# HGRN2 decay attention: the even-position diagonal computed from an elementwise product and a column sum with a ones matrix, with the first key growth moved into the projection generator

A Trainium2 kernel in Tile, reviewed for correctness before it was run.

## The reference

~~~python
import math
import jax
import jax.numpy as jnp
from jax import lax
import numpy as np
D_MODEL = 1024
BATCH = 1
SEQ = 256
DEPTH = 4
N_MIXERS = 3
N_A = (DEPTH + 2) // N_MIXERS
N_B = (DEPTH + 1) // N_MIXERS
N_C = DEPTH // N_MIXERS
DA_HEADS = 8
DA_HEAD_DIM = 64
DA_QK = 2 * DA_HEADS * DA_HEAD_DIM
DA_V = DA_HEADS * 2 * DA_HEAD_DIM
HG_EXPAND = 128
HG_HEADS = D_MODEL // HG_EXPAND
HG_KDIM = HG_EXPAND
HG_VDIM = D_MODEL // HG_HEADS
HG_FDIM = HG_HEADS * HG_KDIM
HG_CHUNK = 64
SW_Q_HEADS = 16
SW_KV_HEADS = 2
SW_HEAD_DIM = 64
SW_GROUP = SW_Q_HEADS // SW_KV_HEADS
SW_WINDOW = 128
SW_IN = SW_Q_HEADS * SW_HEAD_DIM + 2 * SW_KV_HEADS * SW_HEAD_DIM
N_BUCKETS = 32
MAX_DISTANCE = 128
N_BIAS_HEADS = 16
BLOCK = 128
D_FF = 4 * D_MODEL
PLE_DIM = 256
ALPHA = (2 * DEPTH) ** 0.25
BETA = (8 * DEPTH) ** -0.25
LN_EPS = 1e-5
RMS_EPS = 1e-6
kernel_name = "hybrid_diffattn_hgrn2_swa_sink_trunk"
def layer_norm(x, g, b):
    x32 = x.astype(jnp.float32)
    mu = jnp.mean(x32, axis=-1, keepdims=True)
    var = jnp.mean(jnp.square(x32 - mu), axis=-1, keepdims=True)
    y = (x32 - mu) * lax.rsqrt(var + LN_EPS) * g.astype(jnp.float32) + b.astype(jnp.float32)
    return y.astype(x.dtype)
def rms_norm(x, g):
    x32 = x.astype(jnp.float32)
    y = x32 * lax.rsqrt(jnp.mean(jnp.square(x32), axis=-1, keepdims=True) + RMS_EPS)
    return (y * g.astype(jnp.float32)).astype(x.dtype)
def t5_bucket(rel):
    n = jnp.maximum(rel, 0)
    max_exact = N_BUCKETS // 2
    nf = jnp.maximum(n, 1).astype(jnp.float32)
    large = max_exact + (jnp.log(nf / max_exact) / math.log(MAX_DISTANCE / max_exact)
                         * (N_BUCKETS - max_exact)).astype(jnp.int32)
    large = jnp.minimum(large, N_BUCKETS - 1)
    return jnp.where(n < max_exact, n, large)
def diff_attention(h, w_in, lam, subln, w_out, rel_bias, layer_idx):
    B, S, _ = h.shape
    H, d = DA_HEADS, DA_HEAD_DIM
    q, k, v = jnp.split(h @ w_in, [DA_QK, 2 * DA_QK], axis=-1)
    q = q.reshape(B, S, 2 * H, d).transpose(0, 2, 1, 3) * (d ** -0.5)
    k = k.reshape(B, S, 2 * H, d).transpose(0, 2, 1, 3)
    v = v.reshape(B, S, H, 2 * d).transpose(0, 2, 1, 3)
    lam_init = 0.8 - 0.6 * math.exp(-0.3 * layer_idx)
    lam32 = lam.astype(jnp.float32)
    lam_full = jnp.exp(jnp.sum(lam32[0] * lam32[1])) - jnp.exp(jnp.sum(lam32[2] * lam32[3])) + lam_init
    pos = jnp.arange(S, dtype=jnp.int32)
    outs = []
    for blk in range(S // BLOCK):
        qs = blk * BLOCK
        ke = qs + BLOCK
        s = jnp.einsum('bmqd,bmkd->bmqk', q[:, :, qs:ke], k[:, :, :ke]).astype(jnp.float32)
        rel = pos[qs:ke, None] - pos[None, :ke]
        bias = rel_bias[t5_bucket(rel)].astype(jnp.float32).transpose(2, 0, 1)
        s = jnp.where(rel >= 0, s + bias, -jnp.inf)
        a = jax.nn.softmax(s, axis=-1).reshape(B, H, 2, BLOCK, ke)
        a = a[:, :, 0] - lam_full * a[:, :, 1]
        outs.append(jnp.einsum('bhqk,bhkv->bhqv', a.astype(v.dtype), v[:, :, :ke]))
    o = jnp.concatenate(outs, axis=2)
    o = rms_norm(o, subln) * (1.0 - lam_init)
    o = o.transpose(0, 2, 1, 3).reshape(B, S, DA_V)
    return o @ w_out
def hgrn2(h, w_in, gnorm, w_out, lower_bound):
    B, S, _ = h.shape
    H, dk, dv, C = HG_HEADS, HG_KDIM, HG_VDIM, HG_CHUNK
    q, f, i, g = jnp.split(h @ w_in, 4, axis=-1)
    q = jax.nn.silu(q.astype(jnp.float32))
    lb = lower_bound.astype(jnp.float32)
    f = lb + (1.0 - lb) * jax.nn.sigmoid(f.astype(jnp.float32))
    logf = jnp.log(f)
    kin = 1.0 - f
    def to_chunks(t, dim):
        return t.reshape(B, S // C, C, H, dim).transpose(1, 0, 3, 2, 4)
    qc, kc, gc = to_chunks(q, dk), to_chunks(kin, dk), to_chunks(logf, dk)
    vc = to_chunks(i.astype(jnp.float32), dv)
    causal = jnp.tril(jnp.ones((C, C), dtype=bool))
    def step(state, inp):
        q_, k_, v_, g_ = inp
        G = jnp.cumsum(g_, axis=2)
        G_last = G[:, :, -1:, :]
        o_inter = jnp.einsum('bhtk,bhkv->bhtv', q_ * jnp.exp(G), state)
        diff = G[:, :, :, None, :] - G[:, :, None, :, :]
        decay = jnp.exp(jnp.where(causal[:, :, None], diff, -jnp.inf))
        A = jnp.einsum('bhtk,bhsk,bhtsk->bhts', q_, k_, decay)
        o = o_inter + jnp.einsum('bhts,bhsv->bhtv', A, v_)
        new_state = (jnp.exp(G_last[:, :, 0, :])[..., None] * state
                     + jnp.einsum('bhsk,bhsv->bhkv', k_ * jnp.exp(G_last - G), v_))
        return new_state, o
    s0 = jnp.zeros((B, H, dk, dv), jnp.float32)
    _, o = lax.scan(step, s0, (qc, kc, vc, gc))
    o = o.transpose(1, 0, 3, 2, 4).reshape(B, S, H, dv)
    o = rms_norm(o, gnorm) * jax.nn.silu(g.astype(jnp.float32).reshape(B, S, H, dv))
    o = o.reshape(B, S, H * dv).astype(h.dtype)
    return o @ w_out
def swa_sink_attention(h, w_in, sinks, w_out, rel_bias):
    B, S, _ = h.shape
    Hq, Hk, G, d, W = SW_Q_HEADS, SW_KV_HEADS, SW_GROUP, SW_HEAD_DIM, BLOCK
    NB = S // W
    q, k, v = jnp.split(h @ w_in, [Hq * d, Hq * d + Hk * d], axis=-1)
    q = q.reshape(B, NB, W, Hk, G, d) * (d ** -0.5)
    k = k.reshape(B, NB, W, Hk, d)
    v = v.reshape(B, NB, W, Hk, d)
    def prev_block(t):
        return jnp.concatenate([jnp.zeros_like(t[:, :1]), t[:, :-1]], axis=1)
    kb = jnp.concatenate([prev_block(k), k], axis=2)
    vb = jnp.concatenate([prev_block(v), v], axis=2)
    s = jnp.einsum('bnqhgd,bnkhd->bnhgqk', q, kb).astype(jnp.float32)
    qi = jnp.arange(W, dtype=jnp.int32)[:, None]
    kj = jnp.arange(2 * W, dtype=jnp.int32)[None, :]
    rel = qi + W - kj
    bias = rel_bias[t5_bucket(rel)].astype(jnp.float32).transpose(2, 0, 1).reshape(Hk, G, W, 2 * W)
    in_window = (rel >= 0) & (rel < SW_WINDOW)
    key_valid = (jnp.arange(NB, dtype=jnp.int32)[:, None, None] * W + kj[None] - W) >= 0
    mask = in_window[None] & key_valid
    s = jnp.where(mask[None, :, None, None], s + bias, -jnp.inf)
    sink = sinks.astype(jnp.float32).reshape(Hk, G)[None, None, :, :, None, None]
    m = jnp.maximum(jnp.max(s, axis=-1, keepdims=True), sink)
    e = jnp.exp(s - m)
    a = e / (jnp.sum(e, axis=-1, keepdims=True) + jnp.exp(sink - m))
    o = jnp.einsum('bnhgqk,bnkhd->bnqhgd', a.astype(vb.dtype), vb).reshape(B, S, Hq * d)
    return o @ w_out
def setup_inputs(seed: int = 0) -> dict:
    key = jax.random.key(seed)
    ks = jax.random.split(key, 24)
    f32 = jnp.float32
    D = D_MODEL
    def nrm(k, shape, scale):
        return jax.random.normal(k, shape, f32) * scale
    return {
        "x": nrm(ks[0], (BATCH, SEQ, D), 1.0),
        "p": nrm(ks[1], (DEPTH, BATCH, SEQ, PLE_DIM), 1.0),
        "rel_bias": nrm(ks[2], (N_BUCKETS, N_BIAS_HEADS), 0.5),
        "hg_lower_bound": nrm(ks[3], (DEPTH, HG_FDIM), 0.1),
        "da_w_in": nrm(ks[4], (N_A, D, 2 * DA_QK + DA_V), D ** -0.5),
        "da_lambda": nrm(ks[5], (N_A, 4, DA_HEAD_DIM), 0.1),
        "da_subln": 1.0 + nrm(ks[6], (N_A, 2 * DA_HEAD_DIM), 0.02),
        "da_w_out": nrm(ks[7], (N_A, DA_V, D), DA_V ** -0.5 * BETA),
        "hg_w_in": nrm(ks[8], (N_B, D, 2 * HG_FDIM + 2 * D), D ** -0.5),
        "hg_gnorm": 1.0 + nrm(ks[9], (N_B, HG_VDIM), 0.02),
        "hg_w_out": nrm(ks[10], (N_B, D, D), D ** -0.5 * BETA),
        "sw_w_in": nrm(ks[11], (N_C, D, SW_IN), D ** -0.5),
        "sw_sinks": nrm(ks[12], (N_C, SW_Q_HEADS), 0.5),
        "sw_w_out": nrm(ks[13], (N_C, SW_Q_HEADS * SW_HEAD_DIM, D), (SW_Q_HEADS * SW_HEAD_DIM) ** -0.5 * BETA),
        "ln_g": 1.0 + nrm(ks[14], (DEPTH, 2, D), 0.02),
        "ln_b": nrm(ks[15], (DEPTH, 2, D), 0.02),
        "w_up": nrm(ks[16], (DEPTH, D, D_FF), D ** -0.5),
        "w_down": nrm(ks[17], (DEPTH, D_FF, D), D_FF ** -0.5 * BETA),
        "w_ple": nrm(ks[18], (DEPTH, PLE_DIM, D), PLE_DIM ** -0.5 * 0.5),
        "w_ple_gate": nrm(ks[19], (DEPTH, D, D), D ** -0.5),
    }
def reference(x, p, rel_bias, hg_lower_bound, da_w_in, da_lambda, da_subln, da_w_out,
              hg_w_in, hg_gnorm, hg_w_out, sw_w_in, sw_sinks, sw_w_out,
              ln_g, ln_b, w_up, w_down, w_ple, w_ple_gate):
    lb_sm = jax.nn.softmax(hg_lower_bound.astype(jnp.float32), axis=0)
    lb_all = jnp.cumsum(lb_sm, axis=0) - lb_sm[0]
    h = x
    for i in range(DEPTH):
        kind, j = i % N_MIXERS, i // N_MIXERS
        if kind == 0:
            y = diff_attention(h, da_w_in[j], da_lambda[j], da_subln[j], da_w_out[j], rel_bias, i)
        elif kind == 1:
            y = hgrn2(h, hg_w_in[j], hg_gnorm[j], hg_w_out[j], lb_all[i])
        else:
            y = swa_sink_attention(h, sw_w_in[j], sw_sinks[j], sw_w_out[j], rel_bias)
        h = layer_norm(ALPHA * h + y, ln_g[i, 0], ln_b[i, 0])
        u = jnp.square(jax.nn.relu(h @ w_up[i])) @ w_down[i]
        h = layer_norm(ALPHA * h + u, ln_g[i, 1], ln_b[i, 1])
        h = h + jax.nn.sigmoid(h @ w_ple_gate[i]) * (p[i] @ w_ple[i])
    return h
_drawn_inputs = setup_inputs
def setup_inputs(seed=0):
    import zlib
    import numpy as np
    out = dict(_drawn_inputs(seed))
    spreads = {}
    factors = {'hg_lower_bound': 8.0, 'da_subln': 8.0, 'hg_gnorm': 21.524, 'sw_sinks': 8.0}
    for name, (base, spread) in spreads.items():
        noise = np.random.default_rng([zlib.crc32(name.encode()), seed]).standard_normal(out[name].shape)
        drawn = base * np.exp(spread * noise) if base else spread * noise
        out[name] = jnp.asarray(drawn.astype(out[name].dtype))
    for name, factor in factors.items():
        out[name] = (out[name] * factor).astype(out[name].dtype)
    return out
~~~

## The kernel before

This version passed the check below.

Parts that the change does not touch are left out, as marked.

~~~python
import math
import numpy as np
import concourse.bass as bass
from concourse import mybir
from concourse.masks import make_identity
F32 = mybir.dt.float32
F32R = mybir.dt.float32r
BF16 = mybir.dt.bfloat16
U8 = mybir.dt.uint8
AF = mybir.ActivationFunctionType
ALU = mybir.AluOpType
PSUM = bass.MemoryType.PSUM
DRAM = bass.MemoryType.DRAM
P = 128
D = 1024
S = 256
KT = D // P
DEPTH = 4
ALPHA = (2 * DEPTH) ** 0.25
LN_EPS = 1e-5
RMS_EPS = 1e-6
NEG = -1.0e30
UL = 384
LEVELS = [1, 2, 4, 8, 16, 32, 64]
CH = 2048
HC = 1024
WBUF = 8
RBUF = 3
LS, LV, RV = 3, 2, 1
TAIL = 3
WARM = 11
NA = (2, 2, 3, 2)
def backward(ap):
    dims = [list(d) for d in ap.ap]
    step, n = dims[-1]
    dims[-1] = [-step, n]
    return bass.AP(ap.tensor, ap.offset + (n - 1) * step, dims)
class Weights:
    def __init__(self, tiles):
# ... lines 40 to 47 left out
class Trunk:
    def __init__(self, tc, ctx, ins, out):
# ... lines 50 to 59 left out
        self.cp = ec(tc.tile_pool(name="cp", bufs=1))
        self.wp = ec(tc.tile_pool(name="wp", bufs=1))
        self.hp = ec(tc.tile_pool(name="hp", bufs=1))
        self.sp = ec(tc.tile_pool(name="sp", bufs=4))
        self.ps = ec(tc.tile_pool(name="ps", bufs=4, space=PSUM))
        self.dr = ec(tc.tile_pool(name="dr", bufs=1, space=DRAM))
# ... lines 66 to 68 left out
    def mm_ps(self):
        return self.ps.tile([P, 512], F32, name=self.nm("mm"), tag="mm")
    def acc_ps(self):
        return self.ps.tile([P, 512], F32, name=self.nm("acc"), tag="acc")
# ... lines 73 to 75 left out
    def fill(self, us):
        while us > 0.05 and self.queue:
            try:
                us -= next(self.queue[0])
            except StopIteration:
                self.queue.pop(0)
    def fill_to(self, gen):
        while any(g is gen for g in self.queue):
            try:
                next(self.queue[0])
            except StopIteration:
                self.queue.pop(0)
    def fill_all(self):
        while self.queue:
            self.fill_to(self.queue[0])
    def split(self, hi, lo, src):
        return (
            self.nc.scalar.activation(hi, src, AF.Copy),
# ... lines 94 to 97 left out
    def behind(self, r, engine):
        for n, name in reversed(self.marks[engine]):
            if self.wpos > n:
                self.tc.add_manual_dep(
# ... lines 102 to 108 left out
    def raw(self, shape):
        return self.wp.tile(shape, F32, name=self.nm("wr"), tag="wr", bufs=RBUF)
    def preload(self, pieces=1):
        self.ahead.append(self.read_w(pieces))
    def load_w(self, pieces=1, begin=None):
        return self.ahead.pop(0) if self.ahead else self.read_w(pieces, begin)
    def read_w(self, pieces, begin=None):
        nc = self.nc
# ... lines 117 to 128 left out
        for o in range(0, CH, HC):
            for t, tag in zip(tiles, ("wh", "wl")):
                t.append(self.wp.tile([P, HC], F32R, name=self.nm(tag), tag=tag, bufs=WBUF))
            step = min(self.step, CH // pieces)
            for r in range(0, HC, step):
                if begin:
                    load(o + r)
                a, b = self.split(
                    tiles[0][-1][:, r : r + step], tiles[1][-1][:, r : r + step],
                    raw[:, o + r : o + r + step],
# ... lines 139 to 142 left out
    def mm3(self, out, l, r, start, stop):
        mm = self.nc.tensor.matmul
        mm(out, l[0], r[0], start=start, stop=False)
        mm(out, l[0], r[1], start=False, stop=False)
        mm(out, l[1], r[0], start=False, stop=stop)
    def tokmm(self, out, hT, kts, blk, w, offs, start, stop, n=512):
        sl = slice(blk * P, blk * P + P)
        for i, kt in enumerate(kts):
            self.mm3(
                out, [x[:, kt, sl] for x in hT], w.sl(offs[i], n),
# ... lines 153 to 155 left out
    def colmm(self, bank, hT, w, col, width):
        mm = self.nc.tensor.matmul
        ws = [w.sl(kt * width + col, P) for kt in range(KT)]
        for kt, (wh, _) in enumerate(ws):
            mm(bank, wh, hT.both[:, kt].rearrange("p a t -> p (a t)"), start=kt == 0, stop=False)
            yield 0.23
        for kt, (_, wl) in enumerate(ws):
            mm(bank[:, S:], wl, hT[0][:, kt, :], start=False, stop=kt == KT - 1)
            yield 0.12
    def join(self, out, bank, rev=False):
        x = self.wp.tile([P, S], F32, name=self.nm("cr"), tag="cr", bufs=2)
# ... lines 167 to 190 left out
    def first_half(self, evac, pool):
        ps = [self.mm_ps() for _ in range(2)]
        for c in range(2):
            w = self.load_w(4, lambda n: n % 2 or self.load_x(4 * c + n, pool))
            for n in range(4):
                kt = 4 * c + n
                wh, wl = w.sl(512 * n, 512)
                for m, (x, r) in enumerate(((0, wh), (1, wh), (0, wl))):
                    for blk in range(2):
                        self.nc.tensor.matmul(
                            ps[blk], self.hT[x][:, kt, blk * P : blk * P + P], r,
                            start=kt == 0 and m == 0, stop=kt == KT - 1 and m == 2,
# ... lines 203 to 211 left out
    def new_hT(self):
        t = self.hp.tile([P, KT, 2, S], F32R, name=self.nm("hT"), tag="hT", bufs=2)
        return Tokens(t)
    def load_x(self, k, pool):
        xr = pool.tile([P, 2, S], F32, name=self.nm("qk"), tag="qk", bufs=4)
        self.nc.sync.dma_start(xr, self.ins["xT"][:, k : k + 2])
        self.split(self.hT[0][:, k : k + 2], self.hT[1][:, k : k + 2], xr)
    def setup(self):
        nc, cp = self.nc, self.cp
        self.hT = self.new_hT()
        z = self.wp.tile([P, 512], BF16, name="z", tag="cr", bufs=2)
        nc.vector.memset(z, 0.0)
        pz = self.acc_ps()
        for _ in range(WARM):
            nc.tensor.matmul(pz, z[:, :P], z, start=True, stop=True)
        self.ident = cp.tile([P, P], F32, name="ident")
        make_identity(nc, self.ident)
        self.mhalf = cp.tile([P, 4], F32, name="mhalf")
        nc.gpsimd.memset(self.mhalf, -0.5)
    def bias_rows(self, pool):
        nc, cp, ins = self.nc, self.cp, self.ins
        rb = cp.tile([32, 16], F32, name="rb")
        oh = pool.tile([32, UL], F32, name=self.nm("aT"), tag="aT", bufs=6)
        nc.sync.dma_start(rb, ins["rel_bias"])
        nc.sync.dma_start(oh, ins["onehot"])
        mk = pool.tile([16, 2, UL], F32, name=self.nm("e"), tag="e", bufs=2)
        nc.sync.dma_start(mk, ins["bmask"].rearrange("a i -> (a i)").partition_broadcast(16))
        yield
        pu = self.acc_ps()
        nc.tensor.matmul(pu[:16, :UL], rb, oh, start=True, stop=True)
        self.ud = []
        for a in range(2):
            u = pool.tile([16, UL], F32, name=self.nm("aT"), tag="aT", bufs=6)
# ... lines 245 to 247 left out
            d = self.dr.tile([16, UL], F32, name=f"ud{a}")
# ... lines 249 to 251 left out
    def setup3(self):
        self.h = [self.hp.tile([P, D], F32, name=f"h{b}") for b in range(2)]
        for b in range(2):
            self.nc.sync.dma_start(self.h[b], self.ins["x"][b * P : b * P + P, :])
    def bias_tile(self, pool):
        return pool.tile([P, 16, 256], F32, name=self.nm("bt"), tag="bt", bufs=1)
    def load_bias(self, bt, a, lo, hi):
        d = self.ud[a]
        src = bass.AP(d.tensor, d.offset + lo * UL, [[1, P], [UL, hi - lo], [1, 256]])
        self.nc.sync.dma_start(bt[:, lo:hi], src)
    def load_ln(self, i, j):
        g = self.hp.tile([P, D], F32, name=self.nm("lng"), tag="lng", bufs=1)
        b = self.hp.tile([P, D], F32, name=self.nm("lnb"), tag="lnb", bufs=1)
# ... lines 265 to 267 left out
    def rpow(self, out, var, scale, eps):
        nc = self.nc
        n = var.shape[-1]
        t = self.sp.tile([P, n], F32, name=self.nm("rp"), tag=f"rp{n}")
        nc.vector.tensor_scalar(t, var, scale, eps, op0=ALU.mult, op1=ALU.add)
        nc.gpsimd.tensor_tensor(out, t, self.mhalf[:, :n], op=ALU.pow)
    def to_hT(self, src, blk, hT):
        nc = self.nc
        sl = slice(blk * P, blk * P + P)
        for hf in range(2):
            pt = self.mm_ps()
            for j in range(4):
                c = (hf * 4 + j) * P
                nc.tensor.transpose(pt[:, j * P : j * P + P], src[:, c : c + P], self.ident)
            ks = slice(hf * 4, hf * 4 + 4)
            pv = pt.rearrange("p (k t) -> p k t", k=4)
            self.split(hT[0][:, ks, sl], hT[1][:, ks, sl], pv)
    def layer_norm(self, blk, acc, gb):
        nc = self.nc
        h = self.h[blk]
        st = self.sp.tile([P, 2, 6], F32, name=self.nm("bs"), tag="bs")
# ... lines 289 to 292 left out
        mv = self.sp.tile([P, 2], F32, name=self.nm("mv"), tag="mv")
        nc.vector.bn_aggr(mv, st)
        rs = self.sp.tile([P, 1], F32, name=self.nm("rs"), tag="rs")
# ... lines 296 to 306 left out
    def scores(self, qs, ks):
        ps = [[self.acc_ps() for _ in range(2)] for _ in range(2)]
        sc = [
            [[ps[b][m][:, i * (P + P * b) : (i + 1) * (P + P * b)] for b in range(2)]
# ... lines 311 to 313 left out
        for b in range(2):
            for i in range(2):
                for m in range(2):
                    r = slice(64 * m, 64 * m + 64)
                    self.nc.tensor.matmul(
                        sc[i][m][b], qs[i][r, b * P : b * P + P], ks[i][r, 0 : b * P + P],
                        start=True, stop=True,
# ... lines 321 to 352 left out
    def ple(self, i):
# ... lines 354 to 356 left out
        def gen(blk):
            if blk == 0:
                pr = self.raw([P, 2, S])
                nc.sync.dma_start(pr, self.ins["pT"][i])
                for t in ("prh", "prl"):
                    ph.append(
                        self.wp.tile([P, 2, S], F32R, name=self.nm(t), tag=t, bufs=1)
                    )
                self.split(ph[0], ph[1], pr)
                w.append(self.load_w())
            pp = self.hp.tile([P, D], F32, name=self.nm("pp"), tag=f"pp{blk}")
# ... lines 368 to 375 left out
    def ffn(self, i, last):
        nc, tc = self.nc, self.tc
        hT = self.hT
        NJ = 16
        with tc.tile_pool(name=f"fp{i}", bufs=4) as fp:
            pad = fp.tile([P, 96], F32, name=self.nm("pad"), tag="pad", bufs=1)
            nc.gpsimd.memset(pad[:, :1], 0.0)
            us = {}
            def new_u(j):
                us[j] = [
                    fp.tile([P, 2, S], F32R, name=self.nm(t), tag=t, bufs=TAIL + 2)
                    for t in ("uh", "ul")
                ]
            def relu2(ps, n):
                r = fp.tile([P, 512], F32, name=self.nm("r"), tag="r", bufs=2)[:, :n]
# ... lines 391 to 395 left out
            def up_tok(js, blk):
# ... lines 397 to 402 left out
                kn = KT // len(js)
                for c, w in enumerate(wa[js]):
                    yield from self.tokmm(
                        ps[:, :n], hT, range(kn * c, kn * c + kn), blk, w,
# ... lines 407 to 409 left out
                def fin():
                    for i, j in enumerate(js):
                        pt = self.mm_ps()
                        for c in range(2):
                            o = (2 * i + c) * P
                            nc.tensor.transpose(
                                pt[:, c * P : c * P + P], r[:, o : o + P], self.ident
                            )
                        sl = slice(blk * P, blk * P + P)
                        pv = pt[:, :256].rearrange("p (k t) -> p k t", k=2)
                        self.split(us[j][0][:, :, sl], us[j][1][:, :, sl], pv)
                fins.append(fin)
            def up(j):
                r = fp.tile([P, 512], F32, name=self.nm("r"), tag="r", bufs=2)
# ... lines 424 to 427 left out
                new_u(j)
                self.split(us[j][0], us[j][1], r.rearrange("p (k t) -> p k t", k=2))
            fins = []
            na = NA[i]
# ... lines 432 to 443 left out
            self.fill_all()
            acc = [[self.acc_ps() for _ in range(2)] for _ in range(2)]
            def down(j, w, blk, hf):
                yield from self.tokmm(
# ... lines 448 to 487 left out
            for blk in range(2):
# ... lines 489 to 504 left out
                for acc1, (o, n) in pieces:
                    s = slice(o, o + n)
                    sg = fp.tile([P, 512], F32, name=self.nm("sg"), tag="sg", bufs=2)[:, :n]
# ... lines 508 to 517 left out
    def diff_attention(self, i):
# ... lines 519 to 523 left out
        with tc.tile_pool(name=f"ap{i}", bufs=2) as ap:
            hT = self.hT
            v = ap.tile([P, 2, D], F32, name=self.nm("v"), tag="v", bufs=1)
# ... lines 527 to 543 left out
            lamt = ap.tile([P, 4, 64], F32, name=self.nm("lam"), tag="lam", bufs=1)
# ... lines 545 to 547 left out
            sub = ap.tile([P, P], F32, name=self.nm("sub"), tag="sub", bufs=1)
            nc.sync.dma_start(sub, ins["da_subln"][j].partition_broadcast(P))
            ls = ap.tile([P, 2], F32, name=self.nm("ls"), tag="ls", bufs=1)
            lj = ap.tile([P, 64], F32, name=self.nm("lj"), tag="lj", bufs=1)
# ... lines 552 to 557 left out
            nlam = ap.tile([P, 1], F32, name=self.nm("nlam"), tag="nlam", bufs=1)
# ... lines 559 to 562 left out
            def qk_gen(hd):
                def done(c, ps):
                    if c == 0:
                        qks[hd] = ap.tile([P, 2, S], F32, name=self.nm("qk"), tag="qk", bufs=4)
                    self.join(qks[hd][:, c, :], ps, c == 0)
                return self.push(self.col2(hT, done))
            def soft2(hd):
                qk = [qks.pop(hd), qks.pop(hd + 1)]
                sc = self.scores([x[:, 0] for x in qk], [x[:, 1] for x in qk])
                for i in range(2):
                    soft(hd + i, sc[i])
            def soft(hd, sc):
                e = ap.tile([P, 2, 384], F32, name=self.nm("e"), tag="e", bufs=2)
                mx = self.sp.tile([P, 2, 2], F32, name=self.nm("mx"), tag="mx")
                sm = self.sp.tile([P, 2, 2], F32, name=self.nm("sm"), tag="sm")
                for b, s in enumerate(spans):
                    for m in range(2):
                        nc.vector.tensor_tensor_reduce(
# ... lines 581 to 585 left out
                for m in range(2):
                    for b, s in enumerate(spans):
                        x = nc.scalar.activation(
                            e[:, m, s], e[:, m, s], AF.Exp, bias=mx[:, b, m : m + 1],
# ... lines 590 to 592 left out
                rec = self.sp.tile([P, 2, 2], F32, name=self.nm("rec"), tag="rec", bufs=8)
                nc.vector.reciprocal(rec, sm)
                cf = self.sp.tile([P, 2], F32, name=self.nm("cf"), tag="cf")
                nc.vector.scalar_tensor_tensor(
                    cf, rec[:, :, 1], nlam, sm[:, :, 0], op0=ALU.mult, op1=ALU.mult
                )
                for b, s in enumerate(spans):
                    nc.vector.scalar_tensor_tensor(
                        e[:, 0, s], e[:, 1, s], cf[:, b : b + 1], e[:, 0, s],
# ... lines 602 to 604 left out
            def attT(hd):
                e = es.pop(hd)
                pt = self.mm_ps()
                for n in range(3):
                    s = slice(n * P, n * P + P)
                    nc.tensor.transpose(pt[:, s], e[:, 0, s], self.ident)
                aT = ap.tile([P, 384], F32, name=self.nm("aT"), tag="aT", bufs=6)
                nc.scalar.copy(aT, pt[:, :384])
                aTs[hd] = aT
            def pv(hd):
                aT, rec = aTs.pop(hd), recs.pop(hd)
                c = slice(hd * P, hd * P + P)
                po = self.acc_ps()
                mm = nc.tensor.matmul
                mm(po[:, 0:P], aT[:, 0:P], v[:, 0, c], start=True, stop=True)
                mm(po[:, P:S], aT[:, P:S], v[:, 0, c], start=True, stop=False)
                mm(po[:, P:S], aT[:, S:384], v[:, 1, c], start=False, stop=True)
                sq = self.sp.tile([P, 2], F32, name=self.nm("sq"), tag="sq")
                o = ap.tile([P, S], F32, name=self.nm("o"), tag="o", bufs=2)
# ... lines 624 to 629 left out
                rs = self.sp.tile([P, 2], F32, name=self.nm("rs2"), tag="rs2")
# ... lines 631 to 640 left out
            def outT(hd):
                o, pt = osb.pop(hd), pos.pop(hd)
                for b in range(2):
                    s = slice(b * P, b * P + P)
                    nc.tensor.transpose(pt[:, S + b * P : S + b * P + P], o[:, s], self.ident)
                self.split(
                    *(x[:, hd, :].rearrange("p (b t) -> p b t", b=2) for x in oT),
                    backward(pt[:, S:].rearrange("p (b t) -> p b t", b=2)),
# ... lines 649 to 698 left out
    def swa(self, i):
# ... lines 700 to 702 left out
        with tc.tile_pool(name=f"ap{i}", bufs=2) as ap:
# ... lines 704 to 708 left out
            kv = ap.tile([P, 2, S], F32, name=self.nm("kv"), tag="kv", bufs=1)
            v = ap.tile([P, 2, P], F32, name=self.nm("v"), tag="v", bufs=1)
# ... lines 711 to 715 left out
            sk = ap.tile([P, 16], F32, name=self.nm("sk"), tag="sk", bufs=1)
            nc.sync.dma_start(sk, ins["sw_sinks"][0].partition_broadcast(P))
            sk8 = ap.tile([P, 16], F32, name=self.nm("sk8"), tag="sk8", bufs=1)
            nc.vector.tensor_scalar(sk8, sk, 8.0, None, op0=ALU.mult)
            qs, es, aTs = {}, {}, {}
            def q_gen(c):
                def done(n, ps):
                    q = ap.tile([P, S], F32, name=self.nm("q"), tag="q", bufs=6)
# ... lines 724 to 726 left out
            def soft2(a):
                sc = self.scores([qs.pop(a), qs.pop(a + 1)], [kv[:, 0]] * 2)
                for i in range(2):
                    soft(a + i, sc[i])
            def soft(a, sc):
                e = ap.tile([P, 2, 384], F32, name=self.nm("e"), tag="e", bufs=4)
                mx = self.sp.tile([P, 2, 2], F32, name=self.nm("mx"), tag="mx")
                sm = self.sp.tile([P, 2, 2], F32, name=self.nm("sm"), tag="sm")
# ... lines 735 to 747 left out
                se = self.sp.tile([P, 2, 2], F32, name=self.nm("se"), tag="se")
                nc.vector.tensor_tensor(se, mx, skb[1], op=ALU.add)
                for g in range(2):
                    for b, s in enumerate(spans):
                        nc.scalar.activation(
                            e[:, g, s], e[:, g, s], AF.Exp, bias=mx[:, b, g : g + 1],
# ... lines 754 to 758 left out
                for g in range(2):
                    for b, s in enumerate(spans):
                        nc.vector.tensor_scalar(
                            e[:, g, s], e[:, g, s], sm[:, b, g : g + 1], None, op0=ALU.mult
                        )
                es[a] = e
            def attT(a):
                e = es.pop(a)
                aTs[a] = []
                for g in range(2):
                    pt = self.acc_ps()
                    for n in range(3):
                        s = slice(n * P, n * P + P)
                        nc.tensor.transpose(pt[:, s], e[:, g, s], self.ident)
                    t = ap.tile([P, 384], F32, name=self.nm("aT"), tag=f"aT{g}", bufs=3)
                    nc.scalar.copy(t, pt[:, :384])
                    aTs[a].append(t)
            def pv(a):
                aT = aTs.pop(a)
                po = self.acc_ps()
                mm = nc.tensor.matmul
                rs = [slice(64 * g, 64 * g + 64) for g in range(2)]
                for r, t in zip(rs, aT):
# ... lines 782 to 784 left out
                for r, t in zip(rs, aT):
                    mm(po[r, P:S], v[:, 1, r], t[:, S:384], start=False, stop=True)
                self.split(
                    *(x[:, a, :].rearrange("p (b t) -> p b t", b=2) for x in oT),
                    backward(po[:, :S].rearrange("p (b t) -> p b t", b=2)),
# ... lines 790 to 792 left out
            self.fill(2.6)
            pt = self.acc_ps()
            for b in range(2):
                s = slice(b * P, b * P + P)
                nc.tensor.transpose(pt[:, s], kv[:, 1, s], self.ident)
            nc.scalar.copy(v.rearrange("p a t -> p (a t)"), pt[:, :S])
            def pv2(a):
# ... lines 800 to 824 left out
            self.fill_all()
            self.out_part(3, 0)
            self.out_end(i, (1, 2, 3))
    def hgrn2(self, i):
        nc, tc, ins = self.nc, self.tc, self.ins
        with tc.tile_pool(name=f"ap{i}", bufs=2) as ap:
            hT = self.hT
            v = ap.tile([P, 2, D], F32, name=self.nm("v"), tag="v", bufs=1)
            sg = ap.tile([P, 2, D], F32, name=self.nm("sgt"), tag="sgt", bufs=1)
            def ihalf(hf):
                def evac(blk, ps):
                    nc.scalar.copy(v[:, blk, hf * 512 : hf * 512 + 512], ps)
                return self.push(self.half(hT, evac))
            i0 = ihalf(0)
            self.finish_hT()
            hl = ap.tile([P, DEPTH, KT], F32, name=self.nm("hl"), tag="hl", bufs=1)
            nc.sync.dma_start(hl, ins["hg_lb"])
            hm = ap.tile([P, KT], F32, name=self.nm("hm"), tag="hm", bufs=1)
            nc.vector.tensor_tensor(hm, hl[:, 0, :], hl[:, 1, :], op=ALU.max)
            for d in range(2, DEPTH):
                nc.vector.tensor_tensor(hm, hm, hl[:, d, :], op=ALU.max)
            for d in range(DEPTH):
                nc.vector.tensor_tensor(hl[:, d, :], hl[:, d, :], hm, op=ALU.subtract)
            nc.scalar.activation(hl, hl, AF.Exp)
            nc.vector.tensor_tensor(hm, hl[:, 0, :], hl[:, 1, :], op=ALU.add)
            for d in range(2, DEPTH):
                nc.vector.tensor_tensor(hm, hm, hl[:, d, :], op=ALU.add)
            nc.vector.reciprocal(hm, hm)
            lb = ap.tile([P, KT], F32, name=self.nm("lb"), tag="lb", bufs=1)
            ol = ap.tile([P, KT], F32, name=self.nm("ol"), tag="ol", bufs=1)
            for d in range(1, i + 1):
                if d == 1:
                    nc.vector.tensor_tensor(lb, hl[:, d, :], hm, op=ALU.mult)
                else:
                    nc.vector.tensor_tensor(ol, hl[:, d, :], hm, op=ALU.mult)
                    nc.vector.tensor_tensor(lb, lb, ol, op=ALU.add)
            nc.vector.tensor_scalar(ol, lb, -1.0, 1.0, op0=ALU.mult, op1=ALU.add)
            gn = ap.tile([P, P], F32, name=self.nm("gn"), tag="gn", bufs=1)
            nc.sync.dma_start(gn, ins["hg_gnorm"][0].partition_broadcast(P))
            NL = len(LEVELS)
            lmask = ap.tile([P, NL, 256], U8, name=self.nm("lm"), tag="lm", bufs=1)
            lmf = self.raw([P, NL, 64])
            nc.sync.dma_start(lmf, ins["lmask"])
            nc.gpsimd.tensor_copy(
                lmask.rearrange("p l (n t) -> p l n t", n=4),
                lmf.unsqueeze(2).to_broadcast([P, NL, 4, 64]),
            )
            odd = ap.tile([P, 64], F32, name=self.nm("odd"), tag="odd", bufs=1)
            nc.sync.dma_start(odd, ins["lmask"][:, 0])
            even = self.ident.rearrange("p (n two) -> p n two", two=2)[:, :, 0]
            oT = self.new_hT()
            def ghalf(hf):
                def evac(blk, ps):
                    t = sg[:, blk, hf * 512 : hf * 512 + 512]
                    nc.scalar.activation(t, ps, AF.Sigmoid)
                    nc.vector.tensor_tensor(t, t, ps, op=ALU.mult)
                    t3 = t.rearrange("p (a d) -> p a d", a=4)
                    nc.vector.tensor_tensor(
                        t3, t3, gn.unsqueeze(1).to_broadcast([P, 4, P]), op=ALU.mult
                    )
                return self.push(self.half(hT, evac))
            qt, Qt, Kt, Ft, At, Xt, ot, Ct, Tt = {}, {}, {}, {}, {}, {}, {}, {}, {}
            def qf_gen(pr):
                qt[pr] = ap.tile([P, 2, S], F32, name=self.nm("hq"), tag="hq")
                Ft[pr] = ap.tile([P, 2, S], F32, name=self.nm("f"), tag="f")
                for a in range(2):
                    hd = 2 * pr + a
                    def done(c, ps):
                        x = ap.tile([P, S], F32, name=self.nm("sig"), tag="sig", bufs=3)
                        self.join(x, ps)
                        if c == 0:
                            y = ap.tile([P, S], F32, name=self.nm("sig"), tag="sig", bufs=3)
                            nc.scalar.activation(y, x, AF.Sigmoid)
                            nc.vector.tensor_tensor(qt[pr][:, a, :], x, y, op=ALU.mult)
                        else:
                            nc.scalar.activation(x, x, AF.Sigmoid)
                            nc.vector.tensor_scalar(
                                Ft[pr][:, a, :], x, ol[:, hd : hd + 1], lb[:, hd : hd + 1],
                                op0=ALU.mult, op1=ALU.add,
                            )
                    yield from self.col2(hT, done)
                Qt[pr] = ap.tile([P, 2, S], F32, name=self.nm("QP"), tag="QP")
                Kt[pr] = ap.tile([P, 2, S], F32, name=self.nm("KS"), tag="KS")
                nc.vector.tensor_scalar(Kt[pr], Ft[pr], -1.0, 1.0, op0=ALU.mult, op1=ALU.add)
                nc.vector.tensor_tensor(Qt[pr], qt[pr], Ft[pr], op=ALU.mult)
                fv = Ft[pr].rearrange("p a (n two) -> p a n two", two=2)
                Qa = Qt[pr].rearrange("p a (n two) -> p a n two", two=2)
                nc.vector.tensor_tensor(
                    Qa[:, :, :, 1], Qa[:, :, :, 1], fv[:, :, :, 0], op=ALU.mult
                )
                Tt[pr] = ap.tile([P, S], F32, name=self.nm("T"), tag="T1", bufs=1)
                nc.vector.tensor_tensor(
                    Tt[pr].rearrange("p (a n) -> p a n", a=2),
                    fv[:, :, :, 0], fv[:, :, :, 1], op=ALU.mult,
                )
                Ct[pr] = C = ap.tile([P, 4, 2, 64], F32, name=self.nm("QC"), tag="QC", bufs=1)
                nc.scalar.copy(
                    C[:, :, 0], qt[pr].rearrange("p a (b n two) -> p (a b) n two", b=2, two=2)[..., 1]
                )
                for n in range(2):
                    nc.scalar.copy(
                        C[:, :, 1].rearrange("p x (n two) -> p x n two", two=2)[..., n],
                        Qt[pr].rearrange("p a (b n x) -> p (a b) n x", b=2, x=4)[..., 2 + n],
                    )
            def decay(pr):
                q, QP, KS, f = qt.pop(pr), Qt.pop(pr), Kt.pop(pr), Ft.pop(pr)
                C, T = Ct.pop(pr), Tt.pop(pr)
                A = ap.tile([P, 4, P], F32, name=self.nm("A"), tag="A", bufs=3)
                A2 = A.rearrange("p a (n two) -> p a n two", two=2)
                def products(x):
                    ps = self.acc_ps()
                    for n in range(4):
                        a, b = n // 2, n % 2
                        r = x(a, b, n)
                        w = r.shape[-1]
                        nc.tensor.matmul(
                            ps[:, n * w : n * w + w], KS[:, a, b * P : b * P + P], r,
                            start=True, stop=True,
                        )
                    return ps
                def grow(x, h, T, half):
                    v = x.rearrange("p a (n two h) -> p (a n) two h", two=2, h=h)[:, :, half, :]
                    t = T.rearrange("p (n two) -> p n two", two=2)
                    nc.vector.tensor_tensor(
                        v, v, t[:, :, 1 - half : 2 - half].to_broadcast([P, 256 // h, h]),
                        op=ALU.mult,
                    )
                qe = q.rearrange("p a (b n two) -> p a b n two", b=2, two=2)[..., 0]
                pd = products(lambda a, b, n: qe[:, a, b])
                grow(KS, 1, f.rearrange("p a t -> p (a t)"), 0)
                nc.vector.tensor_tensor(
                    A2[..., 0], pd[:, :256].rearrange("p (a n) -> p a n", a=4),
                    even.unsqueeze(1).to_broadcast([P, 4, 64]), op=ALU.mult,
                )
                self.fill(1.3)
                pd = products(lambda a, b, n: C[:, n].rearrange("p x n -> p (x n)"))
                grow(KS, 2, T, 0)
                grow(QP, 2, T, 1)
                Tv = T.rearrange("p (n two) -> p n two", two=2)
                T2 = ap.tile([P, P], F32, name=self.nm("T"), tag="T2", bufs=1)
                nc.vector.tensor_tensor(T2, Tv[:, :, 0], Tv[:, :, 1], op=ALU.mult)
                T = T2
                pv = pd.rearrange("p (a x n) -> p a x n", a=4, x=2)
                nc.vector.tensor_tensor(
                    A2[..., 1], pv[:, :, 0], odd.unsqueeze(1).to_broadcast([P, 4, 64]), op=ALU.mult,
                )
                for n in range(2):
                    nc.vector.copy_predicated(
                        A.rearrange("p a (n x) -> p a n x", x=4)[..., 2 + n],
                        lmask[:, 1, :].rearrange("p (a n two) -> p a n two", a=4, two=2)[..., n],
                        pv[:, :, 1].rearrange("p a (n two) -> p a n two", two=2)[..., n],
                    )
                self.fill(1.3)
                for lv, h in list(enumerate(LEVELS))[2:]:
                    runs = [(0, 32), (64, 96)] if h == 32 else [(0, 64 if h == 64 else P)]
                    pl = self.acc_ps()
                    Qr = QP.rearrange("p a (n two h) -> p a n two h", two=2, h=h)
                    for a in range(2):
                        for b in range(2):
                            n = 2 * a + b
                            g = 64 // h // len(runs)
                            w = 64 // len(runs)
                            for r, (lo, hi) in enumerate(runs):
                                o = n * 64 + r * w
                                n0 = (b * len(runs) + r) * g
                                nc.tensor.matmul(
                                    pl[lo:hi, o : o + w],
                                    KS[:, a, b * P + lo : b * P + hi],
                                    Qr[:, a, n0 : n0 + g, 1, :],
                                    start=True, stop=True,
                                )
                    n2 = 512 // (2 * h)
                    Tv = T.rearrange("p (n two) -> p n two", two=2)
                    Qa = QP.rearrange("p a (n two h) -> p (a n) two h", two=2, h=h)
                    Ka = KS.rearrange("p a (n two h) -> p (a n) two h", two=2, h=h)
                    nc.vector.tensor_tensor(
                        Ka[:, :, 0, :], Ka[:, :, 0, :],
                        Tv[:, :, 1:2].to_broadcast([P, n2, h]), op=ALU.mult,
                    )
                    nc.vector.tensor_tensor(
                        Qa[:, :, 1, :], Qa[:, :, 1, :],
                        Tv[:, :, 0:1].to_broadcast([P, n2, h]), op=ALU.mult,
                    )
                    if h < 64:
                        T2 = ap.tile([P, n2], F32, name=self.nm("T"), tag=f"T{h}", bufs=1)
                        nc.vector.tensor_tensor(T2, Tv[:, :, 0], Tv[:, :, 1], op=ALU.mult)
                        T = T2
                    Av = A.rearrange("p a (n two h) -> p a n two h", two=2, h=h)[:, :, :, 1, :]
                    pv4 = pl[:, :256].rearrange("p (a n h) -> p a n h", a=4, h=h)
                    mk4 = lmask[:, lv, :].rearrange("p (a n h) -> p a n h", a=4, h=h)
                    for r, (lo, hi) in enumerate(runs):
                        x = slice(r, r + 1) if len(runs) > 1 else slice(None)
                        nc.vector.copy_predicated(
# ... lines 1018 to 1021 left out
                    self.fill(1.3)
                px = self.acc_ps()
                for a in range(2):
                    nc.tensor.matmul(
                        px[:, a * P : a * P + P], KS[:, a, 0:P], QP[:, a, P:S], start=True, stop=True
                    )
                AX = ap.tile([P, 2, P], F32, name=self.nm("AX"), tag="AX", bufs=3)
                nc.scalar.copy(AX.rearrange("p a t -> p (a t)"), px[:, :S])
                At[pr], Xt[pr] = A, AX
            def pv(pr):
                A, AX = At.pop(pr), Xt.pop(pr)
                po = self.acc_ps()
                mm = nc.tensor.matmul
                for a in range(2):
                    c = slice((2 * pr + a) * P, (2 * pr + a) * P + P)
# ... lines 1037 to 1041 left out
                o = ap.tile([P, 4, P], F32, name=self.nm("o"), tag="o")
                sq = self.sp.tile([P, 4], F32, name=self.nm("sq4"), tag="sq4")
# ... lines 1044 to 1047 left out
                rs = self.sp.tile([P, 4], F32, name=self.nm("rs4"), tag="rs4")
                self.rpow(rs, sq, 1.0 / P, RMS_EPS)
                ot[pr] = (o, po, rs)
            def norm(pr):
                o, po, rs = ot[pr]
                for a in range(2):
                    c = slice((2 * pr + a) * P, (2 * pr + a) * P + P)
# ... lines 1055 to 1060 left out
            def outT(pr):
                o, _, _ = ot.pop(pr)
                pt = self.acc_ps()
                for n in range(4):
                    nc.tensor.transpose(pt[:, n * P : n * P + P], o[:, n, :], self.ident)
                ks = slice(2 * pr, 2 * pr + 2)
                self.split(oT[0][:, ks, :], oT[1][:, ks, :], pt.rearrange("p (k t) -> p k t", k=2))
            g0 = ghalf(0)
            qf = [self.push(qf_gen(pr)) for pr in range(4)]
# ... lines 1070 to 1135 left out
def pack(inputs, depth=DEPTH):
# ... lines 1137 to 1180 left out
    lm = np.zeros((P, len(LEVELS), 64), np.float32)
    for lv, h in enumerate(LEVELS):
        t = np.arange(P)
        tr = t[(t // h) % 2 == 1]
# ... lines 1185 to 1205 left out
def kernel(**inputs):
# ... lines 1207 to 1212 left out
    for name, arr in packed.items():
        arrays[f"in_{name}_dram"] = arr
        aps[name] = nc.dram_tensor(
            f"in_{name}_dram", arr.shape, mybir.dt.from_np(arr.dtype), kind="ExternalInput"
        ).ap()
    out = nc.dram_tensor("out_0_dram", (1, S, D), F32, kind="ExternalOutput").ap()
# ... lines 1219 to 1223 left out
~~~

## The change

The even diagonal entries of the intra-chunk matrix A need only one dot product per token, so the change replaces four full fp32 key-query products by an elementwise multiply of `Kt` and `qt` at even positions. The result is split into high and low F32R parts and summed over partitions by two F32R matmuls against a ones matrix. The first growth of the keys (even positions times the next forget gate) moves into `qf_gen`, so `decay` no longer needs `q` or `f`. Their tiles can then drop to one buffer each.

~~~diff
--- before.py
+++ after.py
@@ -871,8 +871,10 @@
             )
             odd = ap.tile([P, 64], F32, name=self.nm("odd"), tag="odd", bufs=1)
             nc.sync.dma_start(odd, ins["lmask"][:, 0])
             even = self.ident.rearrange("p (n two) -> p n two", two=2)[:, :, 0]
+            ones = ap.tile([P, P], F32R, name=self.nm("ones"), tag="ones", bufs=1)
+            nc.gpsimd.memset(ones.bitcast(F32), 1.0)
             oT = self.new_hT()
             def ghalf(hf):
                 def evac(blk, ps):
                     t = sg[:, blk, hf * 512 : hf * 512 + 512]
@@ -882,12 +884,12 @@
                     nc.vector.tensor_tensor(
                         t3, t3, gn.unsqueeze(1).to_broadcast([P, 4, P]), op=ALU.mult
                     )
                 return self.push(self.half(hT, evac))
-            qt, Qt, Kt, Ft, At, Xt, ot, Ct, Tt = {}, {}, {}, {}, {}, {}, {}, {}, {}
+            qt, Qt, Kt, Ft, At, Xt, ot, Ct, Tt, Dt = ({} for _ in range(10))
             def qf_gen(pr):
-                qt[pr] = ap.tile([P, 2, S], F32, name=self.nm("hq"), tag="hq")
-                Ft[pr] = ap.tile([P, 2, S], F32, name=self.nm("f"), tag="f")
+                qt[pr] = ap.tile([P, 2, S], F32, name=self.nm("hq"), tag="hq", bufs=1)
+                Ft[pr] = ap.tile([P, 2, S], F32, name=self.nm("f"), tag="f", bufs=1)
                 for a in range(2):
                     hd = 2 * pr + a
                     def done(c, ps):
                         x = ap.tile([P, S], F32, name=self.nm("sig"), tag="sig", bufs=3)
@@ -911,8 +913,24 @@
                 Qa = Qt[pr].rearrange("p a (n two) -> p a n two", two=2)
                 nc.vector.tensor_tensor(
                     Qa[:, :, :, 1], Qa[:, :, :, 1], fv[:, :, :, 0], op=ALU.mult
                 )
+                d = ap.tile([P, S], F32, name=self.nm("sig"), tag="sig", bufs=3)
+                dh, dl = [
+                    ap.tile([P, S], F32R, name=self.nm("d"), tag=f"d{n}", bufs=1)
+                    for n in range(2)
+                ]
+                nc.vector.tensor_tensor(
+                    d.rearrange("p (x n) -> p x n", x=2),
+                    *(y.rearrange("p a (n two) -> p a n two", two=2)[..., 0]
+                      for y in (Kt[pr], qt[pr])), op=ALU.mult,
+                )
+                self.split(dh, dl, d)
+                Dt[pr] = (dh, dl)
+                Kv = Kt[pr].rearrange("p a (n two) -> p a n two", two=2)
+                nc.vector.tensor_tensor(
+                    Kv[:, :, :, 0], Kv[:, :, :, 0], fv[:, :, :, 1], op=ALU.mult
+                )
                 Tt[pr] = ap.tile([P, S], F32, name=self.nm("T"), tag="T1", bufs=1)
                 nc.vector.tensor_tensor(
                     Tt[pr].rearrange("p (a n) -> p a n", a=2),
                     fv[:, :, :, 0], fv[:, :, :, 1], op=ALU.mult,
@@ -926,9 +944,9 @@
                         C[:, :, 1].rearrange("p x (n two) -> p x n two", two=2)[..., n],
                         Qt[pr].rearrange("p a (b n x) -> p (a b) n x", b=2, x=4)[..., 2 + n],
                     )
             def decay(pr):
-                q, QP, KS, f = qt.pop(pr), Qt.pop(pr), Kt.pop(pr), Ft.pop(pr)
+                QP, KS = Qt.pop(pr), Kt.pop(pr)
                 C, T = Ct.pop(pr), Tt.pop(pr)
                 A = ap.tile([P, 4, P], F32, name=self.nm("A"), tag="A", bufs=3)
                 A2 = A.rearrange("p a (n two) -> p a n two", two=2)
                 def products(x):
@@ -948,16 +966,15 @@
                     nc.vector.tensor_tensor(
                         v, v, t[:, :, 1 - half : 2 - half].to_broadcast([P, 256 // h, h]),
                         op=ALU.mult,
                     )
-                qe = q.rearrange("p a (b n two) -> p a b n two", b=2, two=2)[..., 0]
-                pd = products(lambda a, b, n: qe[:, a, b])
-                grow(KS, 1, f.rearrange("p a t -> p (a t)"), 0)
+                pd = self.acc_ps()[:, :256]
+                for n, x in enumerate(Dt.pop(pr)):
+                    nc.tensor.matmul(pd, ones, x, start=n == 0, stop=n == 1)
                 nc.vector.tensor_tensor(
-                    A2[..., 0], pd[:, :256].rearrange("p (a n) -> p a n", a=4),
+                    A2[..., 0], pd.rearrange("p (a n) -> p a n", a=4),
                     even.unsqueeze(1).to_broadcast([P, 4, 64]), op=ALU.mult,
                 )
-                self.fill(1.3)
                 pd = products(lambda a, b, n: C[:, n].rearrange("p x n -> p (x n)"))
                 grow(KS, 2, T, 0)
                 grow(QP, 2, T, 1)
                 Tv = T.rearrange("p (n two) -> p n two", two=2)
~~~

## The check

The check is the build for the chip, then a run in the instruction-level simulator with its race detector on. The run must end, and the outputs must be finite and agree with the reference within bounds. The ways it can end:

A. it passes
B. a data race: two accesses to the same memory (SBUF, PSUM or DRAM) that nothing orders, a PSUM bank conflict among them
C. a semaphore race: a wait that different increments can meet, or an increment or clear that is not ordered with a wait and can change what the wait sees
D. deadlock or hang: instructions wait on each other for ever, whether the build finds the cycle, the simulator stops, or the run times out
E. NaN or inf turns up in an output or on the way
F. wrong values: finite, but they differ from the reference by more than the check allows
G. a read of memory that was never written or still holds another tile's data, or an access out of bounds
H. the build refuses the kernel: no space, an operand or instruction that the hardware rules do not allow, or a check of the builder such as low-precision accumulation
I. the chip stops the program with an error

## The review, before the run

**Algebra of the diagonal.** The old code took `KS^T q` at even t and kept s = t through `even`. The new code forms d[k, a, n] = K[k, a, 2n]·q[k, a, 2n]. `ones^T d` puts the sum over k on every partition, and `even` again keeps s = 2n. Column a·128 + b·64 + n falls in group 2a + b under `pd.rearrange("p (a n) -> p a n", a=4)`, which is A's block order. The masked product still writes every even column of A.

**Order of the key growth.** d must read ungrown keys. `nc.vector.tensor_tensor(d...)` stands before `Kv[:, :, :, 0] *= fv[:, :, :, 1]`, and both touch the same tile, so Tile orders the write after the read. The new multiply equals the removed `grow(KS, 1, f, 0)`: even element times the odd neighbour's f. `C`, `Qt` and `Tt` do not read K, and the `C` products in `decay` still see grown keys.

**`hq` and `f` at one buffer.** Every access to `qt[pr]` and `Ft[pr]` now lies inside `qf_gen(pr)`: evacuation, K, Q, d, growth, T and the copies into C. `decay` pops neither. `fill` and `fill_to` drain `queue[0]` before the next generator, so `qf_gen(pr+1)` first writes these tags after the last recorded access of the previous pair. Entries left in the dictionaries add no accessor.

**`d0` and `d1` at one buffer.** They are written in the tail of `qf_gen(pr)` and read at the start of `decay(pr)`. `QC` and `T1` already live this way with one buffer, and `decay` reads them later than `Dt`. No yield lies between the d writes and the T and C writes, so the next pair's tail cannot split them. Dropping one `self.fill(1.3)` leaves the generators no further ahead at each point, so it cannot bring pair pr+1's tail forward. It could only hurt an unseen caller that relied on fills alone. The stored handles `qf` and `g0` suggest `fill_to` is used, but those lines are hidden.

**`sig` at three buffers.** d is one more short-lived tile: multiply, then split. Earlier `sig` tiles have had their last use by then.

**PSUM.** `pd` is one `acc` bank, 256 fp32 columns of 512. The flags are `start=n == 0, stop=n == 1`, so the first matmul clears the bank and the second accumulates on the same columns and quadrants. One VectorE read follows, and Tile orders it. The number of `acc` tiles per call is unchanged.

**SBUF.** Added per partition: `ones` 512 B and two d parts of 1 KiB each, 2.5 KiB in all. Removed: one 2 KiB buffer each of `hq` and `f`, 4 KiB. The pool shrinks by 1.5 KiB.

**Shapes and Python.** `Kt` and `qt` views are [P, 2, 128], matching d viewed as [P, 2, 128]. Ten names receive ten dictionaries. The matmul is K = 128, M = 128, N = 256 with both operands F32R.

**Numerics.** 1.0 is exact in any rounded fp32 form. High plus low restores d nearly to fp32, and accumulation is fp32. All terms are finite, so masked zeros stay zero.

**Least trust.** `nc.gpsimd.memset(ones.bitcast(F32), 1.0)` writes an F32R matmul operand through an fp32 view, while the other F32R operands visible here are written as F32R by `split`. A build check that wants such an operand produced with an F32R output would refuse this. Nothing in the code or the documented rules shows such a check, the bytes are valid, and the bitcast names the same tile, so the write should be tracked. The hidden driver loop of `hgrn2` comes second.

Chances: A 0.69, B 0.02, C 0.01, D 0.05, E 0.01, F 0.04, G 0.03, H 0.14, I 0.01.

Forecast: A

## The result

The version passed the check. It also gave the right result on a Trainium2 chip.

## An earlier try

An earlier version of this change was refused by the build:

~~~text
AssertionError: memset: ap has dtype dt.float32r, which MEMSET cannot write (the compiler back end fails NEFF generation with NCC_IXCG864, an ISA check); memset a float32 bitcast of the access pattern instead, ap.bitcast(dt.float32), which fills it with the constant's float32 bits (a float32r matmul truncates the low 12 mantissa bits of whatever the tile holds)
  line 1236, in kernel: build(tc, aps, out[0])
  line 1129, in build: Trunk(tc, ctx, ins, out).run(depth)
  line 1123, in run: (self.diff_attention, self.hgrn2, self.swa)[i % 3](i)
  line 876, in hgrn2: nc.gpsimd.memset(ones, 1.0)
~~~

From that version to this one:

~~~diff
--- before.py
+++ after.py
@@ -867,34 +867,34 @@
             nc.sync.dma_start(lmf, ins["lmask"])
             nc.gpsimd.tensor_copy(
                 lmask.rearrange("p l (n t) -> p l n t", n=4),
                 lmf.unsqueeze(2).to_broadcast([P, NL, 4, 64]),
             )
             odd = ap.tile([P, 64], F32, name=self.nm("odd"), tag="odd", bufs=1)
             nc.sync.dma_start(odd, ins["lmask"][:, 0])
             even = self.ident.rearrange("p (n two) -> p n two", two=2)[:, :, 0]
             ones = ap.tile([P, P], F32R, name=self.nm("ones"), tag="ones", bufs=1)
-            nc.gpsimd.memset(ones, 1.0)
+            nc.gpsimd.memset(ones.bitcast(F32), 1.0)
             oT = self.new_hT()
             def ghalf(hf):
                 def evac(blk, ps):
                     t = sg[:, blk, hf * 512 : hf * 512 + 512]
                     nc.scalar.activation(t, ps, AF.Sigmoid)
                     nc.vector.tensor_tensor(t, t, ps, op=ALU.mult)
                     t3 = t.rearrange("p (a d) -> p a d", a=4)
                     nc.vector.tensor_tensor(
                         t3, t3, gn.unsqueeze(1).to_broadcast([P, 4, P]), op=ALU.mult
                     )
                 return self.push(self.half(hT, evac))
             qt, Qt, Kt, Ft, At, Xt, ot, Ct, Tt, Dt = ({} for _ in range(10))
             def qf_gen(pr):
-                qt[pr] = ap.tile([P, 2, S], F32, name=self.nm("hq"), tag="hq")
-                Ft[pr] = ap.tile([P, 2, S], F32, name=self.nm("f"), tag="f")
+                qt[pr] = ap.tile([P, 2, S], F32, name=self.nm("hq"), tag="hq", bufs=1)
+                Ft[pr] = ap.tile([P, 2, S], F32, name=self.nm("f"), tag="f", bufs=1)
                 for a in range(2):
                     hd = 2 * pr + a
                     def done(c, ps):
                         x = ap.tile([P, S], F32, name=self.nm("sig"), tag="sig", bufs=3)
                         self.join(x, ps)
                         if c == 0:
                             y = ap.tile([P, S], F32, name=self.nm("sig"), tag="sig", bufs=3)
                             nc.scalar.activation(y, x, AF.Sigmoid)
                             nc.vector.tensor_tensor(qt[pr][:, a, :], x, y, op=ALU.mult)
@@ -908,21 +908,22 @@
                 Qt[pr] = ap.tile([P, 2, S], F32, name=self.nm("QP"), tag="QP")
                 Kt[pr] = ap.tile([P, 2, S], F32, name=self.nm("KS"), tag="KS")
                 nc.vector.tensor_scalar(Kt[pr], Ft[pr], -1.0, 1.0, op0=ALU.mult, op1=ALU.add)
                 nc.vector.tensor_tensor(Qt[pr], qt[pr], Ft[pr], op=ALU.mult)
                 fv = Ft[pr].rearrange("p a (n two) -> p a n two", two=2)
                 Qa = Qt[pr].rearrange("p a (n two) -> p a n two", two=2)
                 nc.vector.tensor_tensor(
                     Qa[:, :, :, 1], Qa[:, :, :, 1], fv[:, :, :, 0], op=ALU.mult
                 )
-                d, dh, dl = [
-                    ap.tile([P, S], t, name=self.nm("d"), tag=f"d{n}", bufs=1)
-                    for n, t in enumerate((F32, F32R, F32R))
+                d = ap.tile([P, S], F32, name=self.nm("sig"), tag="sig", bufs=3)
+                dh, dl = [
+                    ap.tile([P, S], F32R, name=self.nm("d"), tag=f"d{n}", bufs=1)
+                    for n in range(2)
                 ]
                 nc.vector.tensor_tensor(
                     d.rearrange("p (x n) -> p x n", x=2),
                     *(y.rearrange("p a (n two) -> p a n two", two=2)[..., 0]
                       for y in (Kt[pr], qt[pr])), op=ALU.mult,
                 )
                 self.split(dh, dl, d)
                 Dt[pr] = (dh, dl)
                 Kv = Kt[pr].rearrange("p a (n two) -> p a n two", two=2)
@@ -938,19 +939,19 @@
                 nc.scalar.copy(
                     C[:, :, 0], qt[pr].rearrange("p a (b n two) -> p (a b) n two", b=2, two=2)[..., 1]
                 )
                 for n in range(2):
                     nc.scalar.copy(
                         C[:, :, 1].rearrange("p x (n two) -> p x n two", two=2)[..., n],
                         Qt[pr].rearrange("p a (b n x) -> p (a b) n x", b=2, x=4)[..., 2 + n],
                     )
             def decay(pr):
-                q, QP, KS, f = qt.pop(pr), Qt.pop(pr), Kt.pop(pr), Ft.pop(pr)
+                QP, KS = Qt.pop(pr), Kt.pop(pr)
                 C, T = Ct.pop(pr), Tt.pop(pr)
                 A = ap.tile([P, 4, P], F32, name=self.nm("A"), tag="A", bufs=3)
                 A2 = A.rearrange("p a (n two) -> p a n two", two=2)
                 def products(x):
                     ps = self.acc_ps()
                     for n in range(4):
                         a, b = n // 2, n % 2
                         r = x(a, b, n)
                         w = r.shape[-1]
~~~

## Why

**The ones matrix.** The earlier try decides this place. `nc.gpsimd.memset(ones, 1.0)` was refused with "ap has dtype dt.float32r, which MEMSET cannot write". The present line, `nc.gpsimd.memset(ones.bitcast(F32), 1.0)`, is the form that message asks for, and the build accepted it.

The same message says that a float32r matmul truncates the low 12 mantissa bits of whatever the tile holds. The float32 bits of 1.0 are 0x3F800000, whose low 12 bits are zero, so truncation changes nothing. A constant such as 0.1 (0x3DCCCCCD) would be altered; not run.

**The column sum.** `ones` is [P, P], so each matmul puts the sum over partitions on every output partition. Column n of block a then meets the mask `even`, which keeps row 2n of that block's 128 tokens. The kept value is the dot product that the old matmul gave at s = t.

The flags `start=n == 0, stop=n == 1` make the second matmul add the low part to the high part. The Trainium skill's PSUM page says that a first matmul clears the written-bits of its bank in the quadrants it writes, and that later ones add where the bit is set. On a chip, with `start=True` on both, the second would overwrite and leave only the low part: wrong values, not run.

**Read before growth.** The multiply into `d` reads even columns of `Kt[pr]`. The multiply by `fv[:, :, :, 1]` rewrites those columns in place, later in the code. Tile records the read and orders the write behind it. Swapped, every term in the sum of an even diagonal entry would carry an extra factor f of its odd neighbour: finite and wrong, not run.

The removed `grow(KS, 1, f.rearrange("p a t -> p (a t)"), 0)` did the same multiply. Keeping both would have grown the keys twice.

**One buffer for `hq` and `f`.** The last readers of `qt[pr]` and `Ft[pr]` are now inside `qf_gen(pr)`: the copy into `C[:, :, 0]` for `qt`, and the multiply into `Tt[pr]` for `Ft`. `fill` works on `self.queue[0]` until `StopIteration`, so a generator queued later starts behind them. Had `decay` kept its old reads of `q` and `f`, the next pair's first write could have stood in the code ahead of a reader it must wait for.

**One buffer for `d0` and `d1`.** `qf_gen(pr)` writes them and `decay(pr)` reads them before the `C` products. `QC` and `T1` already crossed the same boundary with `bufs=1` in the version that passed, and their readers come later. The last `yield` lies in the projection loop, so the whole tail is emitted in one piece. Removing one `self.fill(1.3)` takes away a place where another pair's tail could be emitted inside `decay`.

**Space.** Per partition the change adds 512 B for `ones` and 2 KiB for `d0` and `d1`. It removes one 2 KiB slot each of `hq` and `f`.

**What is not settled.** The earlier try stopped at the memset, which comes before the `d` tiles. No run shows whether its three `d` tags and double-buffered `hq` and `f` would have fitted. The generators are queued in the printed line `qf = [self.push(qf_gen(pr)) for pr in range(4)]`, but `push` and the code that calls `decay` are among the lines left out, so how `decay` and the next pair's generator follow each other rests on the pass itself. No run separates the effect of the low part `dl` on accuracy.

## On a chip

The version also gave the right result on a Trainium2 chip, so what the simulator leaves open about float32r operands written through a float32 view is closed for that run. Other timings and input values remain open; nothing shown covers them.

## The review in hindsight

The forecast was right, and the steps that decided it were sound. The review found the `d` multiply ahead of the `Kv` growth, found every use of `qt` and `Ft` inside `qf_gen`, and compared `d0` and `d1` with `QC` and `T1`, which already lived with one buffer.

Its chief doubt pointed the wrong way. It feared that a build check "wants such an operand produced with an F32R output" and gave the build refusal 0.14. The rule in the earlier try's message runs opposite: MEMSET cannot write a float32r access pattern, and the float32 bitcast is the prescribed form. The review did say that no documented rule shown supported the feared check, and it closed the value side correctly with "1.0 is exact in any rounded fp32 form".

One statement reached past the visible code. "High plus low restores d nearly to fp32" depends on the low half of `split`, whose lines are left out. The pass is consistent with it but does not isolate it.

## What to carry to other kernels

MEMSET cannot write a float32r access pattern; a memset of a float32r tile through a float32 bitcast is accepted, and the constant should have its low 12 mantissa bits zero, because the matmul truncates them. When part of an in-place update chain moves from a consumer to a producer, check that each reader of the old value still precedes the rewrite in the code, and that the update is not left in both places. Before cutting a tag to one buffer, list every remaining access and confirm that the next tile's first write stands behind the last of them in code order.
